# A change to a kernel

A Trainium2 kernel in Tile. Each change is traced through the code before it is run; then its result is given, and at the end why.

## The inputs

From the reference program:

~~~python
D_MODEL = 1024
BATCH = 1
SEQ = 256
DEPTH = 2
GRID_W = 64
CTX_LEN = 256
N_EVEN = (DEPTH + 1) // 2
N_ODD = DEPTH // 2
N_MOD = 6
EPS = 1e-6
FOURIER_HEADS = 4
FOURIER_HEAD_DIM = D_MODEL // 8
FOURIER_WIDTH = FOURIER_HEADS * FOURIER_HEAD_DIM
CONV_HEADS = 4
CONV_WIDTH = D_MODEL // 2
CONV_K = 3
EVEN_IN = FOURIER_WIDTH + 3 * CONV_WIDTH
EVEN_MIX = FOURIER_WIDTH + CONV_WIDTH
POOL_WINDOWS = (2, 4, 8, 16)
POOL_GROUPS = 4
POOL_GROUP_DIM = D_MODEL // 8
POOL_WIDTH = POOL_GROUPS * POOL_GROUP_DIM
HEAD_DIM = 64
N_Q_HEADS = (D_MODEL // 2) // HEAD_DIM
N_KV_HEADS = N_Q_HEADS // 4
Q_PER_KV = N_Q_HEADS // N_KV_HEADS
ATTN_WIDTH = N_Q_HEADS * HEAD_DIM
KV_WIDTH = N_KV_HEADS * HEAD_DIM
ODD_IN = POOL_WIDTH + ATTN_WIDTH + 2 * KV_WIDTH
ODD_MIX = POOL_WIDTH + ATTN_WIDTH
WINDOW = 128
BLOCK = 128
ROPE_THETA = 10000.0
N_EXPERTS = 16
N_GROUPS = 4
EXPERTS_PER_GROUP = N_EXPERTS // N_GROUPS
TOP_K = 2
D_EXPERT = D_MODEL // 2
_drawn_inputs = setup_inputs
def setup_inputs(seed: int = 0) -> dict:
    key = jax.random.key(seed)
    ks = jax.random.split(key, 24)
    f32 = jnp.float32
    nrm = lambda k, shape, s: jax.random.normal(k, shape, f32) * s
    D = D_MODEL
    return {
        "x": nrm(ks[0], (BATCH, SEQ, D), 1.0),
        "c": nrm(ks[1], (BATCH, D), 1.0),
        "ctx": nrm(ks[2], (BATCH, CTX_LEN, D), 1.0),
        "c_ctx": nrm(ks[3], (D,), 1.0),
        "ada_w": nrm(ks[4], (DEPTH, D, N_MOD * D), 0.5 * D ** -0.5),
        "ada_b": nrm(ks[5], (DEPTH, N_MOD * D), 0.02),
        "norm_mix_g": 1.0 + nrm(ks[6], (DEPTH, D), 0.02),
        "norm_ffn_g": 1.0 + nrm(ks[7], (DEPTH, D), 0.02),
        "even_w_in": nrm(ks[8], (N_EVEN, D, EVEN_IN), D ** -0.5),
        "even_conv_w": nrm(ks[9], (N_EVEN, CONV_K, CONV_WIDTH), CONV_K ** -0.5),
        "even_w_out": nrm(ks[10], (N_EVEN, EVEN_MIX, D), EVEN_MIX ** -0.5),
        "odd_w_in": nrm(ks[11], (N_ODD, D, ODD_IN), D ** -0.5),
        "odd_pool_w": nrm(ks[12], (N_ODD, POOL_GROUPS, POOL_GROUP_DIM, POOL_GROUP_DIM), POOL_GROUP_DIM ** -0.5),
        "odd_pool_scale": 1.0 + nrm(ks[13], (N_ODD, POOL_WIDTH), 0.02),
        "odd_sink": nrm(ks[14], (N_ODD, N_Q_HEADS), 0.5),
        "odd_w_out": nrm(ks[15], (N_ODD, ODD_MIX, D), ODD_MIX ** -0.5),
        "router_w": nrm(ks[16], (D, N_EXPERTS), D ** -0.5),
        "router_b": nrm(ks[17], (N_EXPERTS,), 0.01),
        "moe_w_gate": nrm(ks[18], (DEPTH, N_EXPERTS, D, D_EXPERT), D ** -0.5),
        "moe_w_up": nrm(ks[19], (DEPTH, N_EXPERTS, D, D_EXPERT), D ** -0.5),
        "moe_w_down": nrm(ks[20], (DEPTH, N_EXPERTS, D_EXPERT, D), D_EXPERT ** -0.5),
        "final_g": 1.0 + nrm(ks[21], (D,), 0.02),
    }
def setup_inputs(seed=0):
    import zlib
    import numpy as np
    out = dict(_drawn_inputs(seed))
    spreads = {}
    factors = {}
    for name, (base, spread) in spreads.items():
        noise = np.random.default_rng([zlib.crc32(name.encode()), seed]).standard_normal(out[name].shape)
        drawn = base * np.exp(spread * noise) if base else spread * noise
        out[name] = __import__('jax').numpy.asarray(drawn.astype(out[name].dtype))
    for name, factor in factors.items():
        out[name] = (out[name] * factor).astype(out[name].dtype)
    return out
~~~

## The kernel

This version passes the check below. Parts that the changes do not touch are left out, as marked.

~~~python
import math
from contextlib import ExitStack
import concourse.bass as bass
import concourse.tile as tile
from concourse import mybir
from concourse.bass import ds
from concourse._compat import with_exitstack
from concourse.masks import make_identity
F32 = mybir.dt.float32
F32R = mybir.dt.float32r
I32 = mybir.dt.int32
AF = mybir.ActivationFunctionType
OP = mybir.AluOpType
AX = mybir.AxisListType
D = 1024
KD = 8
# ... lines 17 to 21 left out
CAP = 128
# ... lines 23 to 26 left out
NPRE = 2
NPIECE = 5
NAHEAD = 4
NPOOL = 10
NPIN = 4
NTMP = 4
BH = 2
# ... lines 34 to 40 stand in the diff
    def _at(self, j, k):
        w = self.width
        n = 1024 // w
        t = self.pieces[k // n][j]
        return t[:, (k % n) * w:(k % n + 1) * w]
    def h(self, k):
        return self._at(0, k)
    def l(self, k):
        return self._at(1, k)
class Stream:
    def __init__(self, tc, ring, nring, npiece):
        self.tc, self.nc, self.ring = tc, tc.nc, ring
        self.nring, self.npiece = nring, npiece
        self.src, self.key, self.split = [], [], []
        self.tiles, self.parts = {}, {}
# ... lines 56 to 58 left out
        self.free = []
# ... lines 60 to 63 left out
        self.after = {}
        self.upto2 = 0
        self.upto = 1 << 30
    def add(self, key, parts, split):
        i = len(self.key)
        self.key.append(key)
        self.src.append(parts)
        self.split.append(split)
        if split:
# ... lines 73 to 89 left out
    def _release(self, i):
        self.tiles.pop(i)
        o = self.owner.pop(i)
        if o[1]:
            self.free.append(o)
        self.load()
    def _prep(self):
        while self.made < len(self.queue) and self.made - self.freed < self.npiece:
# ... lines 98 to 112 left out
            self.parts.setdefault(i, []).append((hi, lo))
# ... lines 114 to 116 left out
    def take(self, key, width=512):
        i = self.taken
        assert self.key[i] == key, (self.key[i], key)
        self.taken += 1
        if self.split[i]:
            self._prep()
            assert len(self.parts[i]) == 2, (key, self.made, self.freed)
            return Parts(self.parts[i], width)
        return self.tiles[i]
    def half(self):
        self.freed += 1
        self._prep()
    def done(self, i=None):
        i = self.taken - 1 if i is None else i
        if self.split[i]:
            self.parts.pop(i)
            self.freed += 1
            self._prep()
        else:
            self._release(i)
            self._prep()
@with_exitstack
def backbone(ctx: ExitStack, tc: tile.TileContext, I, out, dbg=None):
    nc = tc.nc
    dbg = dbg or {}
    V, S, G, T, Q = nc.vector, nc.scalar, nc.gpsimd, nc.tensor, nc.sync
    cp = ctx.enter_context(tc.tile_pool(name="cp", bufs=1))
    ring = ctx.enter_context(tc.tile_pool(name="ring", bufs=1))
    sm = ctx.enter_context(tc.tile_pool(name="sm", bufs=2))
    rs = ctx.enter_context(tc.tile_pool(name="rs", bufs=1))
    psum = ctx.enter_context(tc.tile_pool(name="psum", bufs=1, space=bass.MemoryType.PSUM))
    dram = ctx.enter_context(tc.tile_pool(name="dram", bufs=1, space=bass.MemoryType.DRAM))
    def phase(name):
        return tc.tile_pool(name=name, bufs=1, reuse_waits="tile")
    def mm_t():
        return psum.tile([128, 512], F32, name="mm", tag="mm", bufs=4)
    def y_t():
        return psum.tile([128, 512], F32, name="yp", tag="yp", bufs=2)
    def tr_t():
        return psum.tile([128, 512], F32, name="tr", tag="tr", bufs=2)
# ... lines 157 to 159 left out
    st = Stream(tc, ring, RING, NPIECE)
    def add_sq(key, w, r0, c0, split=True):
        st.add(key, [(lambda t: t, w[r0:r0 + 512, c0:c0 + 512].rearrange("(k p) f -> p k f", p=128))], split)
    def add_ada(l, i, half):
        for s in range(2):
            add_sq(("ada", l, i, half), I["ada_w"][l], s * 512, i * D + half * 512, False)
# ... lines 166 to 168 left out
    def add_quarter(l, i, q):
        v = I["ada_w"][l][:, i * D + q * 256:i * D + q * 256 + 256].rearrange("(k p) f -> p k f", p=128)
        st.add(("adaq", l, i, q), [(lambda t: t.rearrange("p a b -> p (a b)").rearrange("p (k f) -> p k f", f=256), v)],
               False)
    ewi, ewo = I["even_w_in"][0], I["even_w_out"][0]
    owi, owo = I["odd_w_in"][0], I["odd_w_out"][0]
    EV = (0, 1024, 1536, 512)
    def add_ei(b, s):
# ... lines 177 to 184 stand in the diff
        if q == 0:
            add_ei(1, 0)
            add_ei(0, 0)
    add_ei(0, 1)
    add_ei(1, 1)
    EO = [("ei", 2, 0), ("ei", 2, 1), ("ei", 3, 0), ("ei", 3, 1), ("eo", 0, 0), ("eo", 0, 1), ("eo", 1, 0), ("eo", 1, 1)]
    a_it = iter(ADA_EVEN)
    def some(it, n):
        return [next(it) for _ in range((1, 2, 1, 2, NEVEN > 6, NEVEN > 7, NEVEN > 8, NEVEN > 9)[n])]
    for n, (kind, b, s) in enumerate(EO):
        for p in some(a_it, n):
            add_ada(*p)
# ... lines 197 to 200 left out
    for p in ADA_ROUTE:
        add_ada(*p)
    SOLO = [plan.count("S") for plan in PLAN]
    UNITS = []
    for plan, n in zip(PLAN, SOLO):
        solo, pairs = iter(range(n)), iter(range(n, NE, 2))
        UNITS.append([(next(solo),) if x == "S" else (lambda p: (p, p + 1))(next(pairs)) for x in plan])
    ids = [cp.tile([1, NE], I32, name=f"ids{l}") for l in range(2)]
    which = {}
    def expert(l, p):
        if p < 2:
            return slice(p, p + 1)
# ... lines 213 to 233 left out
    for p in ADA_ODD[:NPRE]:
        add_ada(*p)
    add_cols(("oq",), owi, 512)
    st.add(("okv",), [(lambda t: t.rearrange("p a b -> p (a b)").rearrange("p (k f) -> p k f", f=256),
                       owi[:, 1024:1280].rearrange("(k p) f -> p k f", p=128))], True)
    add_cols(("op",), owi, 0)
    for p in ADA_ODD[NPRE:]:
        add_ada(*p)
    for half in range(2):
        add_sq(("oo", half), owo, 0, half * 512)
# ... lines 244 to 251 stand in the diff
    small = ExitStack()
    vp = small.enter_context(phase("vp"))
    vc = vp.tile([16, 128], F32, name="vc")
    S.dma_start(vc[0:8], I["c"].rearrange("b (k p) -> (b k) p", p=128))
    S.dma_start(vc[8:16], I["c_ctx"].rearrange("(k p) -> k p", p=128))
    H = [cp.tile([128, D], F32, name=f"H{c}", tag=f"H{c // 2}", bufs=2) for c in range(4)]
    def load_h(c):
        src = (I["x"], I["ctx"])[c // 2][0]
        Q.dma_start(H[c], src[(c % 2) * 128:(c % 2) * 128 + 128])
    load_h(0)
    load_h(1)
    csm = cp.tile([128, C_SEND], F32, name="csm")
    v1 = vp.tile([128, 128], F32, name="v1")
    for t, src in ((csm, I["k_small"]), (v1[0:96], I["ada_b"].rearrange("l (k p) -> (l k) p", p=128)),
# ... lines 266 to 273 left out
    rw = cp.tile([128, KD, NE], F32, name="rw")
# ... lines 275 to 279 left out
    sel2 = csm[:, C_SEL:C_SEL + 2]
    iop = csm[:, C_IOP:C_IOP + 1]
    idk = csm[:, C_IDT:C_IDT + 4]
    rk4 = csm[:, C_RK:C_RK + 4]
    thr = csm[:, C_THR:C_THR + 4]
    iop2 = csm[:, C_IO2:C_IO2 + 1]
# ... lines 286 to 291 stand in the diff
    V.memset(mhalf, -0.5)
    dum = cp.tile([128, 1], F32, name="dum")
    c1 = cp.tile([128, 128], F32, name="c1")
    c2 = cp.tile([128, 16], F32, name="c2")
    sT = cp.tile([128, KD, 32], F32, name="sT")
    V.memset(sT, 0.0)
    ps = tr_t()
    T.transpose(ps[:, 0:16], vc, idt[0:16, 0:16])
    for j in range(2):
        S.activation(sT[:, :, j], ps[:, 8 * j:8 * j + 8], AF.Silu)
    ps = tr_t()
    T.transpose(ps[:, 0:128], v1, idt)
    V.tensor_copy(c1, ps[:, 0:128])
    idr = cp.tile([128, 128], F32R, name="idr")
    V.tensor_copy(idr, idt)
    small.close()
# ... lines 308 to 310 left out
    def flush():
        while pend:
            pend.pop(0)()
    def ada(l, i, half):
        pa = y_t()
        for s in range(2):
            t = st.take(("ada", l, i, half))
            for j in range(4):
                T.matmul(pa[32 * j:32 * j + 32, :], sT[:, s * 4 + j, :], t[:, j, :],
                         start=(s == 0), stop=(s == 1), skip_group_check=True)
            st.done()
        finish(l, i, half * 4, 4, pa)
    def ada_quarter(l, i, q):
        pa = y_t()
        t = st.take(("adaq", l, i, q)).rearrange("p a b -> p (a b)").rearrange("p (k f) -> p k f", f=256)
        for k in range(KD):
# ... lines 327 to 329 left out
        st.done()
        finish(l, i, q * 2, 2, pa)
    def finish(l, i, k, n, pa):
        part = sm.tile([128, 512], F32, name="part", tag="part", bufs=2)
        S.activation(part[:, 0:n * 128], pa[:, 0:n * 128], AF.Copy)
        flush()
        def fin():
            pc = tr_t()
# ... lines 338 to 343 left out
            if i in (1, 4):
                gc = c1[:, 96 + 8 * l:104 + 8 * l] if i == 1 else c2[:, 8 * l:8 * l + 8]
                V.scalar_tensor_tensor(m, m, 1.0, gc[:, k:k + n, None].to_broadcast([128, n, 2]),
                                       op0=OP.add, op1=OP.mult)
        pend.append(fin)
    def rows(l, i0, i1, ns):
        n = (i1 - i0) * 8
        for s in range(ns):
            pt = tr_t()
            T.transpose(pt[0:n, 0:128], mcol[l][:, i0 * 8:i1 * 8, s], idt)
            rt = sm.tile([32, 128], F32, name="rowt", tag="rowt", bufs=1)
            S.copy(rt[0:n], pt[0:n, 0:128])
            Q.dma_start(mrow[l][s, i0 * 8:i1 * 8], rt[0:n])
    def spread(dst, l, i, s):
        Q.dma_start(dst, mrow[l][s, i * 8:i * 8 + 8].rearrange("k d -> (k d)").partition_broadcast(128))
# ... lines 359 to 362 left out
        S.activation(junk, h, AF.Square, scale=1.0 / 32, accum_out=ss)
# ... lines 364 to 368 left out
        G.tensor_tensor(r, r, mhalf, op=OP.pow)
        return r
    def mm3(o, lh, ll, rh, rl, first, last):
        T.matmul(o, lh, rh, start=first, stop=False)
        T.matmul(o, lh, rl, start=False, stop=False)
        T.matmul(o, ll, rh, start=False, stop=last)
    def split(hi, lo, x, eng):
        i = S.activation(hi, x, AF.Copy)
        eng.tensor_sub(lo, x, hi.bitcast(F32))
        return i
# ... lines 379 to 381 left out
    def route(nch, raw, r, bias):
# ... lines 383 to 388 left out
        st.after[S] = S.activation(aff, lg, AF.Sigmoid).ins
# ... lines 390 to 414 left out
        V.tensor_reduce(mx, gs, axis=AX.X, op=OP.max)
# ... lines 416 to 419 left out
        V.tensor_reduce(mx, og, axis=AX.X, op=OP.max)
# ... lines 421 to 424 left out
        comb = t3(16, "comb")
        V.tensor_mul(comb, oh, aff)
        ws = rs.tile([128, nch], F32, name="ws", tag="ws")
        V.tensor_reduce(ws, comb, axis=AX.X, op=OP.add)
# ... lines 429 to 431 left out
    def positions(nch, oh, n):
# ... lines 433 to 437 left out
        pm = rs.tile([128, nch, n], F32, name="posm", tag="posm")
# ... lines 439 to 452 left out
        for hf in range(2):
# ... lines 454 to 461 left out
    fd = dram.tile([512, D], F32, name="fd")
    with phase("even") as ep:
# ... lines 464 to 467 left out
        def t4k(name, tag, bufs=2):
            return ep.tile([128, D], F32, name=name, tag=tag, bufs=bufs)
        vf = ep.tile([16, 128], F32, name="vf")
        xsb = big("xs", "X").rearrange("p k f -> p (k f)")
        xs = [xsb[:, c * D:(c + 1) * D] for c in range(4)]
# ... lines 473 to 476 left out
        xT = big("xT", "XT")
# ... lines 478 to 537 left out
        st.npiece = 1
# ... lines 539 to 541 left out
        st.npiece = NPIECE
# ... lines 543 to 648 left out
        st.upto = st.key.index(("g", 0, 0)) - 1
# ... lines 650 to 652 left out
        def ffn_in(c):
            s = c // 2
            f = t4k("f", "z")
            for hf in range(2):
                hs = slice(hf * 512, hf * 512 + 512)
# ... lines 658 to 668 left out
        for half in range(2):
            banks = [mm_t() for _ in range(4)]
            hs = slice(half * 512, half * 512 + 512)
            for s in range(2):
# ... lines 673 to 679 left out
                for j in range(1 if s else 2):
                    for c in range(4):
                        cs = slice(c * 128, c * 128 + 128)
                        for k in (range(4) if s else (2 * j, 2 * j + 1)):
                            kk = s * 4 + k
                            mm3(banks[c], mTh[:, kk, cs], mTl[:, kk, cs], w.h(k), w.l(k), kk == 0, kk == 7)
                        if s == 1:
                            add_mod(t2k("am"), H[c][:, hs], banks[c], m2b[c // 2][:, hs], V if half else G)
                            if half:
                                r0.append(rstd_of(H[c], late[:, 0:1024]))
# ... lines 690 to 695 left out
                st.done()
        for c in range(4):
            dump(f"h_even_{c}", H[c])
        m = logits(3)
        ffn_in(2)
        st.npiece, st.limit = 0, st.key.index(("g", 0, 0)) + NAHEAD
        ffn_in(3)
        oh, og, comb = route(4, lg, r0, [lgb[:, c // 2] for c in range(4)])
        pm, pos_m = positions(4, oh, 16)
        dump("f0", fd)
        dump("comb0", comb)
    def mm_unit(o, l, n, name, xh, xl, s, first, last, between=()):
        u = UNITS[l][n]
        w = [st.take((name, l, p)) for p in u]
        i = st.taken - len(u)
        for k in range(4):
            kk = s * 4 + k
            if len(u) == 1:
                mm3(o, xh[:, kk], xl[:, kk], w[0].h(k), w[0].l(k), first and k == 0, last and k == 3)
            else:
                for h in range(2):
                    hs = slice(h * 64, h * 64 + 64)
                    T.matmul(o[hs], xh[:, kk, hs].bitcast(F32), w[h][:, k], start=first and k == 0, stop=last and k == 3,
# ... lines 719 to 721 left out
            if k == 3:
                for h in range(len(u)):
                    st.done(i + h)
# ... lines 725 to 727 left out
    def gu(name, l, n, xh, xl, at={}):
        pp = mm_t()
        def run(fs):
            return lambda: [f() for f in fs]
        for s in range(2):
            mm_unit(pp, l, n, name, xh, xl, s, s == 0, s == 1, [run(at.get(s * 2 + j, ())) for j in range(2)])
        return pp
    def down(pool, l, n, hh, hl, yh, yl):
        for half in range(2):
            pp = y_t()
            mm_unit(pp, l, n, "d", hh, hl, 0, True, True)
            hs = slice(half * 512, half * 512 + 512)
            split(yh[:, hs], yl[:, hs], pp, V)
    def order(l, pool, nch, oh):
        pk = tr_t()
        for c in range(nch):
            T.matmul(pk[0:16, 0:16], one[:, 0:16], oh[:, c], start=(c == 0), stop=(c == nch - 1))
        t16 = lambda n, name: pool.tile([16, n], F32, name=name, tag=name)
        key, kd, kc, place, over, cap = t16(16, "key"), t16(16, "kd"), t16(1, "kc"), t16(1, "place"), t16(1, "over"), t16(1, "cap")
        V.scalar_tensor_tensor(key, pk[0:16, 0:16], 32.0, kb[0:16], op0=OP.mult, op1=OP.add)
        V.tensor_mul(kd, key, idt[0:16, 0:16])
        V.tensor_reduce(kc, kd, axis=AX.X, op=OP.add)
# ... lines 750 to 755 stand in the diff
        V.tensor_scalar(perm, ior[0:16, 0:16], place, None, op0=OP.is_equal)
        pt = tr_t()
        T.matmul(pt[0:1, 0:16], eid[0:16], perm, start=True, stop=True)
        V.tensor_copy(ids[l], pt[0:1, 0:16])
        return perm, cap, over
    def arrange(l, pool, nch, perm, pm, comb, tag):
        n = nch * 128
        pmT = pool.tile([16, n], F32, name="pmT", tag=tag, bufs=2)
        pt = tr_t()
        for c in range(nch):
            T.transpose(pt[0:16, c * 128:(c + 1) * 128], pm[:, c], idt)
        V.tensor_copy(pmT, pt[0:16, 0:n])
        pt = tr_t()
# ... lines 769 to 772 left out
        pt = tr_t()
        for c in range(nch):
            T.transpose(pt[0:16, c * 128:(c + 1) * 128], comb[:, c], idt)
        cbT = pool.tile([16, n], F32, name="cbT", tag=tag, bufs=2)
        V.tensor_copy(cbT, pt[0:16, 0:n])
        pt = tr_t()
# ... lines 779 to 782 left out
        pt = tr_t()
# ... lines 784 to 787 left out
    def spread_ranks(u, rT, n):
        m = 128 // len(u)
        pb = tr_t()
        if len(u) == 1:
            T.matmul(pb[:, 0:n], idr[0:16, u[0]:u[0] + 1].to_broadcast([16, 128]), rT, start=True, stop=True)
        else:
            for h in range(2):
                T.matmul(pb[h * m:h * m + m, 0:n], idt[0:16, u[h]:u[h] + 1].to_broadcast([16, m]), rT.bitcast(F32),
                         start=True, stop=True, skip_group_check=True)
        return pb[:, 0:n], iop if len(u) == 1 else iop2
    def hidden(pool, pg, pu, w):
        sg = pool.tile([128, 512], F32, name="sg", tag="sg", bufs=2)
        S.activation(sg, pg, AF.Silu)
        V.scalar_tensor_tensor(sg, sg, w, pu, op0=OP.mult, op1=OP.mult)
        return sg
    def hid_T(pool, hid, pair):
        pt = tr_t()
        for q in range(4):
            T.transpose(pt[:, q * 128:(q + 1) * 128], hid[:, q * 128:(q + 1) * 128], idt)
# ... lines 807 to 810 left out
        hl = pool.tile([128, 4, 128], F32R, name="hl", tag="hl", bufs=1)
        p4 = pt.rearrange("p (k t) -> p k t", k=4)
        S.activation(hh, p4, AF.Copy)
        V.tensor_sub(hl, p4, hh.bitcast(F32))
        return hh, hl
    def overflow(l, pool, nch, pm, comb, cap, over, load_m5, m5, chunk, tag):
        pt = tr_t()
        T.transpose(pt[0:1, 0:16], over, idt[0:16, 0:16])
        m1 = pool.tile([1, 1], F32, name="ovs", tag="ovs")
        V.tensor_reduce(m1, pt[0:1, 0:16], axis=AX.X, op=OP.max)
        mi = pool.tile([1, 1], I32, name="ovi", tag="ovi")
        V.tensor_scalar(mi, m1, -float(CAP), 0.0, op0=OP.add, op1=OP.max)
        reg = nc.values_load(mi[0:1, 0:1], min_val=0, max_val=1024)
        def body():
# ... lines 825 to 827 left out
            V.tensor_scalar(ce, cap, float(CAP), None, op0=OP.add)
            pc = tr_t()
            T.matmul(pc[:, 0:16], ce.to_broadcast([16, 128]), idt[0:16, 0:16], start=True, stop=True)
            V.tensor_copy(cov[:, 0], pc[:, 0:16])
            for c in reversed(range(nch)):
# ... lines 833 to 841 stand in the diff
                        k = hf * 4 + q
                        T.transpose(pt[:, q * 128:(q + 1) * 128], f[:, k * 128:(k + 1) * 128], idt)
                    V.tensor_copy(fT[:, hf * 4:hf * 4 + 4].rearrange("p k t -> p (k t)"), pt)
                with tc.For_i(0, NE, 1) as e:
                    pg, pu = mm_t(), mm_t()
                    for k in range(KD):
                        for pp, wn, wt in ((pg, "moe_w_gate", "hh"), (pu, "moe_w_up", "hl")):
                            w = pool.tile([128, 512], F32, name="ov_w", tag=wt, bufs=1)
                            S.dma_start(w, I[wn][l, ds(e, 1), k * 128:(k + 1) * 128, :].rearrange("a p f -> (a p) f"))
                            T.matmul(pp, fT[:, k], w, start=(k == 0), stop=(k == KD - 1))
                    sg = pool.tile([128, 512], F32, name="ov_sg", tag="sg", bufs=2)
                    S.activation(sg, pg, AF.Silu)
                    V.tensor_mul(sg, sg, pu)
                    hT = pool.tile([128, 512], F32, name="ov_hT", tag="sg", bufs=2)
                    pt = tr_t()
                    for q in range(4):
                        T.transpose(pt[:, q * 128:(q + 1) * 128], sg[:, q * 128:(q + 1) * 128], idt)
                    V.tensor_copy(hT, pt)
                    py = [y_t(), y_t()]
                    for q in range(4):
                        for hf in range(2):
                            w = pool.tile([128, 512], F32, name="ov_wd", tag=("hh", "hl")[hf], bufs=1)
                            S.dma_start(w, I["moe_w_down"][l, ds(e, 1), q * 128:(q + 1) * 128,
                                                           hf * 512:(hf + 1) * 512].rearrange("a p f -> (a p) f"))
                            T.matmul(py[hf], hT[:, q * 128:(q + 1) * 128], w, start=(q == 0), stop=(q == 3))
                    for hf in range(2):
                        hs = slice(hf * 512, hf * 512 + 512)
                        t = pool.tile([128, 512], F32, name="ov_t", tag="amt", bufs=2)
                        V.scalar_tensor_tensor(t, py[hf], cov[:, c, ds(e, 1)], m5(c)[:, hs], op0=OP.mult, op1=OP.mult)
                        V.tensor_add(H[c][:, hs], H[c][:, hs], t)
        with tc.If(reg > 0):
            body()
    with phase("moe0") as mp:
        xT = {}
# ... lines 876 to 882 stand in the diff
        new_xT(0)
        xg = [mp.tile([128, D], F32, name=f"xg{j}") for j in range(2)]
        st.more(NTMP, lambda: mp.tile([128, 4, 512], F32, name="w", tag="y8", bufs=4), False)
        st.load()
        for t in xg:
            G.memset(t, 0.0)
        def id_weights(name, cw, n):
            t = mp.tile([128, 4, n, 4], F32R, name=name)
# ... lines 891 to 895 left out
        ranks, idw = pm, id_weights("idw2", comb, 2)
        units = UNITS[0]
        NU = len(units)
        def slots(n):
            u = units[n]
            w = 128 // len(u)
            se = mp.tile([128, 4, 128], F32R, name="se", tag="se", bufs=1)
            pp = tr_t()
            for h, p in enumerate(u):
                hs = slice(h * w, h * w + w)
                for c in range(4):
                    V.tensor_scalar(se[:, c, hs], ior[:, 0:w], ranks[:, c, p:p + 1], None, op0=OP.is_equal)
                for c in range(4):
                    T.matmul(pp[hs, 0:4], se[:, c, hs].bitcast(F32), idw[:, c, p].bitcast(F32), start=(c == 0), stop=(c == 3),
                             skip_group_check=True)
            V.tensor_scalar(sli[:, n:n + 1], pp[:, 0:1], OFF, None, op0=OP.add)
            return V.tensor_reduce(slw[:, n:n + 1], pp[:, 1:3], axis=AX.X, op=OP.add)
        def gather(e):
            return G.indirect_dma_start(out=xg[e % 2], out_offset=None, in_=fd,
                                 in_offset=bass.IndirectOffsetOnAxis(ap=sli[:, e:e + 1], axis=0),
                                 bounds_check=511, oob_is_err=False)
        def xpose(e, hf):
            if hf == 0 and e:
                new_xT(e)
            xh, xl = xT[e]
            pt = tr_t()
            for q in range(4):
                k = hf * 4 + q
                T.transpose(pt[:, q * 128:(q + 1) * 128], xg[e % 2][:, k * 128:(k + 1) * 128], idt)
            fs = slice(hf * 4, hf * 4 + 4)
            if xl is None:
                (V.tensor_copy if hf else S.copy)(xh[:, fs].bitcast(F32).rearrange("p k t -> p (k t)"), pt)
            else:
                split(xh[:, fs], xl[:, fs], pt.rearrange("p (k t) -> p k t", k=4), V)
        slots(0)
        gather(0)
        with tc.issue_after(m.ins):
            for p in ADA_ROUTE[:NA1]:
                ada(*p)
        with tc.issue_after(pos_m.ins):
            for p in ADA_ROUTE[NA1:]:
                ada(*p)
            flush()
        def spread_m5():
            for s in range(2):
# ... lines 941 to 947 stand in the diff
        st.after[G] = g1.ins
        st.upto2 = st.key.index(("g", 0, 0)) + NPIN
        for i in range(st.loaded, st.key.index(("g", 0, 0)) + NPOOL):
            st.behind[i] = g1
        st.load()
        spread_m5()
        warm(AF.Silu)
        xpose(0, 0)
        xpose(0, 1)
        ranks, combS, ranksT = arrange(0, mp, 4, perm, pm, comb, "amt")
        st.limit = st.key.index(("g", 1, UNITS[1][2][0]))
# ... lines 959 to 962 left out
        seT = {}
        def slotsT(n):
            pb, io = spread_ranks(units[n], ranksT, 512)
            if n not in seT:
                t = mp.tile([128, 2, 512], F32R, name="seT", tag="seT", bufs=2)
                i = n - (n + NU) % 2
                seT[i], seT[i + 1] = t[:, 0], t[:, 1]
            V.tensor_scalar(seT[n], pb, io, None, op0=OP.is_equal)
        ys = {}
        def down0(n, hh, hl):
            t = mp.tile([128, 2, D], F32R, name="y8", tag="y8", bufs=4)
            ys[n] = (t[:, 0], t[:, 1])
            down(mp, 0, n, hh, hl, *ys[n])
        def combine_unit(ns, c, half, late=False):
            hs = slice(half * 512, half * 512 + 512)
            pp = mm_t()
            i = 0
            for n in ns:
                for t in ys[n]:
                    T.matmul(pp, seT[n][:, c * 128:(c + 1) * 128], t[:, hs], start=(i == 0), stop=(i == 2 * len(ns) - 1))
                    i += 1
            am = mp.tile([128, 512], F32, name="am", tag="amt", bufs=2)
            if late:
                S.copy(am, pp)
                G.tensor_mul(am, am, m5b[:, c // 2, hs])
                G.tensor_add(H[c][:, hs], H[c][:, hs], am)
            else:
                add_mod(am, H[c][:, hs], pp, m5b[:, c // 2, hs], V if ns[-1] == NU - 1 else G)
        work = []
        def more(n):
            for _ in range(n):
                if work:
                    work.pop(0)()
        def combine(ns, cs=range(4)):
            for c in cs:
                for half in range(2):
                    work.append(lambda c=c, half=half: combine_unit(ns, c, half))
        hT = {}
        def hidT(n, hid):
            hT[n] = hid_T(mp, hid, len(units[n]) == 2)
        n4 = -(-(NU - 4) // 4)
        cuts = [(NU - 4) * j // n4 for j in range(n4 + 1)]
        pg = gu("g", 0, 0, *xT[0])
        for n in range(NU):
# ... lines 1007 to 1011 left out
            if n + 1 < NU:
                at[0].append(lambda: xpose(n + 1, 0))
                at[2].append(lambda: xpose(n + 1, 1))
            at[1].append(lambda: slotsT(n))
            if n + 3 < NU:
                at[3].append(lambda: (slots(n + 3), gather(n + 3)))
            pu = gu("u", 0, n, *xT.pop(n), at)
            hid = hidden(mp, pg, pu, slw[:, n:n + 1])
            if n == NU - 1:
                combine(range(NU - 4, NU - 1), (0, 1))
            if n + 1 < NU:
                at = {p: [lambda: more(1)] for p in range(4)}
                at[2].append(lambda: hidT(n, hid))
                pg = gu("g", 0, n + 1, *xT[n + 1], at)
            else:
                more(8)
                hidT(n, hid)
        st.npiece = NPIECE - 1
        down0(NU - 1, *hT.pop(NU - 1))
        combine([NU - 1], (0, 1))
        more(4)
        xo = {}
        def odd_x(c, x):
            r = rstd_of(H[c], x.bitcast(F32) if c < 2 else x, S)
            S.activation(x.bitcast(F32) if c < 2 else x, H[c], AF.Copy, scale=r)
            xo[c] = x
        for c in range(2):
            t = ("whi", "wlo")[c]
            odd_x(c, ring.tile([128, D], F32R, name=f"x{c}", tag=t, bufs=NPIECE))
        for c in (2, 3):
            for half in range(2):
# ... lines 1043 to 1051 stand in the diff
            return op.tile([128, 512], F32, name=name, tag="t2k", bufs=3)
        aA = [a4k(f"a{p}{c}", F32R) for c in range(2) for p in "hl"]
        xX = [t4k(f"x{c}") for c in (2, 3)] + [t4k("qr"), t4k("qT")]
        band = op.tile([128, 2, 4, 256], F32, name="band")
        aA += [a4k(f"a{p}{c}", F32R) for c in (2, 3) for p in "hl"]
        rope = op.tile([128, 2, 2, 64], F32, name="rope")
# ... lines 1058 to 1067 left out
        for p in ADA_ODD[:NPRE]:
            ada(*p)
        aT = []
        def odd_a(c):
            s = c // 2
            ah, al = (t.rearrange("p (k t) -> p k t", k=KD) for t in aA[2 * c:2 * c + 2])
            for hf in range(2):
                pt = tr_t()
                for q in range(4):
                    k = hf * 4 + q
                    T.transpose(pt[:, q * 128:(q + 1) * 128], xo[c].bitcast(F32)[:, k * 128:(k + 1) * 128], idt)
                a = t2k("aT").rearrange("p (k t) -> p k t", k=4)
                fs = slice(hf * 4, hf * 4 + 4)
                for q in range(4):
                    k = hf * 4 + q
                    V.tensor_scalar(a[:, q], pt[:, q * 128:(q + 1) * 128], mcol[1][:, 8 + k, s:s + 1],
                                    mcol[1][:, k, s:s + 1], op0=OP.mult, op1=OP.add)
                i = split(ah[:, fs], al[:, fs], a, G if c >= 2 and hf else V)
            aT.append((ah, al))
# ... lines 1087 to 1092 left out
        st.npiece = NPIECE
        small_loads()
        def rope_to(dst, pp, c, nh):
# ... lines 1096 to 1106 left out
            G.tensor_add(dst, t1[:, :n], t2[:, :n])
        def lat_block(key, between=()):
            banks = [mm_t(), mm_t()]
            for s in range(2):
                w = st.take(key)
                for k in range(4):
                    kk = s * 4 + k
                    for c in range(2):
                        mm3(banks[c], aT[c][0][:, kk], aT[c][1][:, kk], w.h(k), w.l(k), kk == 0, kk == 7)
                    if k == 1:
                        st.half()
                st.done()
# ... lines 1119 to 1149 left out
        pt = tr_t()
# ... lines 1151 to 1158 left out
        def pool_group(g):
            pp = tr_t()
# ... lines 1161 to 1164 left out
            def f():
                p2 = tr_t()
                T.matmul(p2[:, 0:256], pw[:, g], t, start=True, stop=True)
                V.tensor_scalar(t, p2[:, 0:256], c1[:, 124 + g:125 + g], None, op0=OP.mult)
                split(mT[0][0][:, g], mT[0][1][:, g], t, G)
# ... lines 1170 to 1172 left out
        def scores(b, c):
            mx = op.tile([128, 2], F32, name="mx", tag="mx", bufs=3)
            sps = []
            for v in range(2):
                sp = mm_t()
                hs = slice(v * 64, v * 64 + 64)
                T.matmul(sp, qT[hs, c, b * 128:(b + 1) * 128], kT[hs, :], start=True, stop=True)
                sps.append(sp)
            for v in range(2):
                ks = slice(128, 256) if b == 0 else slice(0, 128)
                V.tensor_add(sps[v][:, ks], sps[v][:, ks], mask[:, b])
                V.tensor_reduce(mx[:, v:v + 1], sps[v], axis=AX.X, op=OP.max)
            sk = snk[:, c:c + 5:4]
            nm = op.tile([128, 2], F32, name="nm", tag="nm", bufs=3)
            V.scalar_tensor_tensor(nm, mx, sc, sk, op0=OP.mult, op1=OP.max)
            V.tensor_scalar(nm, nm, -1.0, None, op0=OP.mult)
# ... lines 1189 to 1192 left out
            p = a4k("p").rearrange("p (v t) -> p v t", v=2)
# ... lines 1194 to 1197 left out
            for v in range(2):
                V.tensor_scalar(p[:, v], p[:, v], den[:, v:v + 1], None, op0=OP.mult)
            PN[b, c] = p
        ob = {}
        def attend(b, c):
            p = PN.pop((b, c))
            if c == 0:
                ob[b] = y_t()
            for v in range(2):
                pt = tr_t()
                for q in range(4):
                    T.transpose(pt[:, q * 128:(q + 1) * 128], p[:, v, q * 128:(q + 1) * 128], idt)
                pT = op.tile([128, 4, 128], F32, name="pTT", tag="pTT", bufs=2)
                (S.copy if v else V.tensor_copy)(pT.rearrange("p k t -> p (k t)"), pt)
                hs = slice(v * 64, v * 64 + 64)
                for q in range(4):
                    T.matmul(ob[b][hs, c * 128:(c + 1) * 128], vv[:, q, hs], pT[:, q], start=(q == 0), stop=(q == 3),
                             skip_group_check=True)
            if c == 3:
                bs = slice(b * 128, b * 128 + 128)
                split(mT[1][0][:, :, bs], mT[1][1][:, :, bs], ob[b].rearrange("p (c t) -> p c t", c=4), V)
        units = [(b, c) for b in range(2) for c in range(4)]
        scores(*units[0])
        ada_it = iter(ADA_ODD[NPRE:])
        for n, u in enumerate(units):
            if n + 1 < len(units):
                scores(*units[n + 1])
            if n < 4:
                f = pool_group(n)
# ... lines 1227 to 1237 stand in the diff
        spread(b3b, 1, 3, 0)
        rws, lgb = router_setup(1, op, 1)
        banks = [[mm_t() for _ in range(2)] for _ in range(2)]
        for j, key in enumerate(("oo", "ooa")):
            for half in range(2):
                hs = slice(half * 512, half * 512 + 512)
                w = st.take((key, half))
                for k in range(4):
                    for c in range(2):
                        cs = slice(c * 128, c * 128 + 128)
                        mm3(banks[half][c], mT[j][0][:, k, cs], mT[j][1][:, k, cs], w.h(k), w.l(k),
                            j == 0 and k == 0, j == 1 and k == 3)
                    if k == 1:
                        st.half()
                st.done()
# ... lines 1253 to 1259 stand in the diff
            dump(f"h_odd_{c}", H[c])
# ... lines 1261 to 1277 stand in the diff
        st.more(EXTRA, lambda: mp.tile([128, 4, 512], F32, name="w", tag="w", bufs=EXTRA))
        st.load()
        m5b = mp.tile([128, D], F32, name="m5b1")
        spread(m5b, 1, 5, 0)
        units = UNITS[1]
        NU = len(units)
        ranks, cw, ranksT = pm, comb, None
        xT, slw, sgT = {}, {}, {}
        def gather1(n):
            u = units[n]
            w = 128 // len(u)
            sg = mp.tile([128, 2, 128], F32R, name="sgm", tag="sgm", bufs=2)
            for c in range(2):
                for h, p in enumerate(u):
                    V.tensor_scalar(sg[:, c, h * w:h * w + w], ior[:, 0:w], ranks[:, c, p:p + 1], None, op0=OP.is_equal)
            xh = mp.tile([128, KD, 128], F32R, name="xh1", tag="xh", bufs=2)
            xl = mp.tile([128, KD, 128], F32R, name="xl1", tag="xl", bufs=2) if len(u) == 1 else None
            for hf in range(2):
                pt = tr_t()
                for q in range(4):
                    ks = slice((hf * 4 + q) * 128, (hf * 4 + q) * 128 + 128)
                    i = 0
                    for c in range(2):
                        for part in (fh[c][:, ks], fl[:, c, ks]):
                            T.matmul(pt[:, q * 128:(q + 1) * 128], part, sg[:, c], start=(i == 0), stop=(i == 3))
                            i += 1
                fs = slice(hf * 4, hf * 4 + 4)
                if xl is None:
                    (V.tensor_copy if hf else S.copy)(xh[:, fs].bitcast(F32).rearrange("p k t -> p (k t)"), pt)
                else:
                    split(xh[:, fs], xl[:, fs], pt.rearrange("p (k t) -> p k t", k=4), V)
            xT[n] = (xh, xl)
            pw_ = tr_t()
            p = u[0]
            for c in range(2):
                T.matmul(pw_[:, 0:2], sg[:, c].bitcast(F32), cw[:, c, p:p + 2], start=(c == 0), stop=(c == 1))
            t = mp.tile([128, 1], F32, name="slw1", tag="slw1", bufs=2)
            for h in range(len(u)):
                hs = slice(h * w, h * w + w)
                V.tensor_copy(t[hs], pw_[hs, h:h + 1])
            slw[n] = t
        def slotsT1(n):
            pb, io = spread_ranks(units[n], ranksT, 256)
            t = mp.tile([128, 256], F32R, name="sgT", tag="sgT", bufs=2)
            V.tensor_scalar(t, pb, io, None, op0=OP.is_equal)
# ... lines 1323 to 1329 stand in the diff
                for half in range(2):
                    hs = slice(half * 512, half * 512 + 512)
                    pp = mm_t()
                    for i, t in enumerate(ys[n]):
# ... lines 1334 to 1362 stand in the diff
            V.scalar_tensor_tensor(o, H[c], r, gfb, op0=OP.mult, op1=OP.mult)
            Q.dma_start(out[0, c * 128:(c + 1) * 128], o)
def constants():
    import numpy as np
    f = np.float32
# ... lines 1368 to 1372 left out
    small = np.zeros((128, C_SEND), f)
    for c in range(2):
        small[:, C_SEL + c] = p % 32 == c
    small[:, C_IOP] = p + 1
    for c in range(4):
        small[:, C_IDT + c] = p + 128 * c - OFF
    small[:, C_RK:C_RK + 4] = 4 - np.arange(4)
    small[:, C_THR:C_THR + 4] = 2 - np.arange(4)
# ... lines 1381 to 1386 stand in the diff
    mask = np.stack([np.where(p[None, :] <= p[:, None], 0, NEG), np.where(p[:, None] <= p[None, :], 0, NEG)], 1)
    n = np.arange(256)
    an = 2 * np.pi * (np.outer(n, n) % 256) / 256
    k_dft = np.stack([np.cos(an) / 16, -np.sin(an) / 16], 0).reshape(2, 2, 128, 256).transpose(2, 0, 1, 3)
    band = np.zeros((256, 4, 256))
# ... lines 1392 to 1405 left out
    out = {"k_cst": cst, "k_small": small, "k_dftd": dftd, "k_dft": k_dft, "k_mask": mask, "k_band": band,
# ... lines 1407 to 1412 left out
def kernel(**inputs):
# ... lines 1414 to 1426 left out
    for i, (shape, dtype) in enumerate(_OUTS):
        dt = _mybir.dt.from_np(_np.dtype(dtype))
        outs.append(nc.dram_tensor(f"out_{i}_dram", shape, dt, kind="ExternalOutput").ap())
# ... lines 1430 to 1433 left out
~~~

## The check

Each version is built for the chip and then run in the instruction-level simulator with its race detector on. The run must end, and the outputs must be finite and agree with the reference within bounds. A version can fail by a data race, a semaphore race, a deadlock, NaN or inf, wrong values, a read of memory that it has not written, or a refusal by the build. The simulator fills memory that was never written with NaN and refuses most reads of bytes that still belong to an earlier tile. Tile gives a tile its slot at its first write; tiles of one tag take their slots in the order in which the code first writes them, while other ready work may be reordered; a deadlock over slots is found when the kernel is built.

## Change 1, to the kernel above

~~~diff
--- before.py
+++ after.py
@@ -34,7 +34,7 @@
 NA1 = 2
 FSPLIT = ((0, 1), (0, 1), (0, 1), (0, 1))
 C_TRI, C_ONE, C_IOR, C_END = 0, 128, 256, 384
-C_SEL, C_IOP, C_IDT, C_RK, C_THR, C_IO2, C_EID, C_KBE, C_KB, C_SEND = 0, 2, 3, 7, 11, 15, 16, 17, 18, 34
+C_SEL, C_IOP, C_IDT, C_RK, C_THR, C_IO2, C_EID, C_KBE, C_KB, C_MC, C_SEND = 0, 2, 3, 7, 11, 15, 16, 17, 18, 34, 36
 class Parts:
     def __init__(self, pieces, width):
         self.pieces, self.width = pieces, width
@@ -177,8 +177,7 @@
         add_sq(("ei", b), ewi, s * 512, EV[b])
     ADA_EVEN = [(0, i, h) for i in (2, 3, 4, 5) for h in range(2)] + [(1, 1, 0), (1, 1, 1), (1, 0, 0)][:NEVEN - 8]
     ADA_ROUTE = [(1, 1, 0), (1, 1, 1), (1, 0, 0), (1, 0, 1)][NEVEN - 8:]
-    ADA_ODD = [(1, i, h) for i in (3, 4, 2) for h in range(2)]
-    ADA_ROUTE1 = [(1, 5, 0), (1, 5, 1)]
+    ADA_ODD = [(1, i, h) for i in (3, 4, 2, 5) for h in range(2)]
     for q in range(4):
         for i in (1, 0):
             add_quarter(0, i, q)
@@ -244,8 +243,6 @@
     for half in range(2):
         v = owo[512:1024, half * 512:half * 512 + 512].rearrange("(j c d) n -> j d c n", j=2, c=4)
         st.add(("ooa", half), [((lambda t, j=j: t[j * 64:(j + 1) * 64]), v[j]) for j in range(2)], True)
-    for p in ADA_ROUTE1:
-        add_ada(*p)
     add_moe(1)
     idt = cp.tile([128, 128], F32, name="idt")
     make_identity(nc, idt)
@@ -286,6 +283,7 @@
     eid = csm[:, C_EID:C_EID + 1]
     kbe = csm[:, C_KBE:C_KBE + 1]
     kb = csm[:, C_KB:C_KB + 16]
+    more_cap = csm[:, C_MC:C_MC + 2]
     epst = cp.tile([128, 1], F32, name="epst")
     V.memset(epst, EPS)
     mhalf = cp.tile([128, 1], F32, name="mhalf")
@@ -750,6 +748,7 @@
         V.tensor_scalar(kd, key, kc, None, op0=OP.is_ge)
         V.tensor_reduce(place, kd, axis=AX.X, op=OP.add)
         V.tensor_scalar(cap, place, SOLO[l] + 0.5, -CAP / 2, op0=OP.is_gt, op1=OP.mult)
+        V.tensor_add(cap, cap, more_cap[0:16, l:l + 1])
         V.tensor_scalar(over, kc, kbe[0:16], 1.0 / 32, op0=OP.subtract, op1=OP.mult)
         V.tensor_sub(over, over, cap)
         perm = t16(16, "perm")
@@ -833,9 +832,9 @@
                 V.tensor_tensor(cov[:, c], pm[:, c], cov[:, 0], op=OP.is_gt)
             V.tensor_mul(cov, cov, comb)
             for c in range(nch):
-                f = pool.tile([128, D], F32, name="ov_f", tag=tag, bufs=2)
+                f = pool.tile([128, D], F32, name="ov_f", tag=tag[0], bufs=2)
                 chunk(c, f)
-                fT = pool.tile([128, KD, 128], F32, name="ov_fT", tag=tag, bufs=2)
+                fT = pool.tile([128, KD, 128], F32, name="ov_fT", tag=tag[1], bufs=2)
                 for hf in range(2):
                     pt = tr_t()
                     for q in range(4):
@@ -876,7 +875,7 @@
         def new_xT(n):
             pair = len(UNITS[0][n]) == 2
             xT[n] = tuple(None if pair and t == "xl" else mp.tile([128, KD, 128], F32R, name=t, tag=t, bufs=2)
-                          for t in ("xh", "xl"))
+                          for t in ("xh", "xh"))
         slw = mp.tile([128, 16], F32, name="slw")
         sli = mp.tile([128, 16], I32, name="sli")
         m5b = mp.tile([128, 2, D], F32, name="m5b")
@@ -941,7 +940,7 @@
                 spread(m5b[:, s], 0, 5, s)
         perm, cap, over = order(0, mp, 4, oh)
         overflow(0, mp, 4, pm, comb, cap, over, spread_m5, lambda c: m5b[:, c // 2],
-                 lambda c, t: S.dma_start(t, fd[c * 128:(c + 1) * 128]), "seT")
+                 lambda c, t: S.dma_start(t, fd[c * 128:(c + 1) * 128]), ("seT", "seT"))
         st.after[V] = slots(1).ins
         g1 = gather(1)
         st.npiece, st.limit, st.upto = NPIECE, st.key.index(("g", 0, UNITS[0][2][0])), 1 << 30
@@ -1043,9 +1042,10 @@
                 combine_unit(range(NU - 4, NU), c, half, True)
     fp = ctx.enter_context(phase("fp"))
     fl = fp.tile([128, 2 * D + 32], F32R, name="fl")[:, 0:2 * D].rearrange("p (c f) -> p c f", c=2)
+    def x_t(name, dt=F32):
+        return fp.tile([128, D], dt, name=name, tag="X", bufs=4)
     with phase("odd") as op:
-        def t4k(name):
-            return op.tile([128, D], F32, name=name, tag="X", bufs=4)
+        t4k = x_t
         def a4k(name, dt=F32):
             return op.tile([128, D], dt, name=name, tag="A", bufs=8)
         def t2k(name):
@@ -1227,11 +1227,11 @@
             attend(*u)
             if n < 4:
                 f()
-            if n < 6 - NPRE:
+            if n < 8 - NPRE:
                 ada(*next(ada_it))
             if n == 6:
                 flush()
-                rows(1, 2, 5, 1)
+                rows(1, 2, 6, 1)
         m2b, s4b, b3b = a4k("m2b"), t4k("s4b"), t4k("b3b")
         spread(m2b, 1, 2, 0)
         spread(s4b, 1, 4, 0)
@@ -1253,7 +1253,7 @@
                 if j:
                     for c in range(2):
                         add_mod(t2k("am"), H[c][:, hs], banks[half][c], m2b[:, hs], V if half else G)
-        fh = []
+        fh, fT = [], []
         lg = y_t()
         r1 = []
         for c in range(2):
@@ -1261,17 +1261,21 @@
             r = rstd_of(H[c], a4k("junk"))
             r1.append(r)
             raw_logits(H[c], a4k("hT").rearrange("p (k t) -> p k t", k=KD), lg[:, c * 16:c * 16 + 16], rws[:, 0])
-            f = t4k("f")
+            f = a4k("f")
             V.scalar_tensor_tensor(f, H[c], r, s4b, op0=OP.mult, op1=OP.mult)
             V.tensor_add(f, f, b3b)
             dump(f"f1_{c}", f)
             fh.append(cp.tile([128, D], F32R, name=f"fh{c}", tag="H1", bufs=2))
             split(fh[c], fl[:, c], f, G)
+            fT.append(tuple(x_t(f"f{p}{c}", F32R).rearrange("p (k t) -> p k t", k=KD) for p in "hl"))
+            for hf in range(2):
+                pt = tr_t()
+                for q in range(4):
+                    k = hf * 4 + q
+                    T.transpose(pt[:, q * 128:(q + 1) * 128], f[:, k * 128:(k + 1) * 128], idt)
+                fs = slice(hf * 4, hf * 4 + 4)
+                split(fT[c][0][:, fs], fT[c][1][:, fs], pt.rearrange("p (k t) -> p k t", k=4), V)
         oh, og, comb = route(2, lg, r1, [lgb[:, 0]] * 2)
-        for p in ADA_ROUTE1:
-            ada(*p)
-        flush()
-        rows(1, 5, 6, 1)
         pm, pos_m = positions(2, oh, 16)
         dump("comb1", comb)
     with phase("moe1") as mp:
@@ -1323,7 +1327,7 @@
             sgT[n] = t
         ys = {}
         def down1(n, hh, hl):
-            ys[n] = [mp.tile([128, D], F32R, name=f"{t}1", tag=t, bufs=2) for t in ("yh", "yl")]
+            ys[n] = [x_t(f"{t}1", F32R) for t in ("yh", "yl")]
             down(mp, 1, n, hh, hl, *ys[n])
         def combine1(n):
             for c in range(2):
@@ -1334,29 +1338,61 @@
                         T.matmul(pp, sgT[n][:, c * 128:(c + 1) * 128], t[:, hs], start=(i == 0), stop=(i == 1))
                     am = mp.tile([128, 512], F32, name="am", tag="amt", bufs=2)
                     add_mod(am, H[c][:, hs], pp, m5b[:, hs], V if n == NU - 1 else G)
+        def dense(os, name, xs, s, first, last):
+            w = st.take((name, 1, 0))
+            for k in range(4):
+                for o, (xh, xl) in zip(os, xs):
+                    mm3(o, xh[:, s * 4 + k], xl[:, s * 4 + k], w.h(k), w.l(k), first and k == 0, last and k == 3)
+                if k == 1:
+                    st.half()
+            st.done()
+        pgs, pus = ([mm_t(), mm_t()] for _ in range(2))
+        for s in range(2):
+            dense(pgs, "g", fT, s, s == 0, s == 1)
         perm, cap, over = order(1, mp, 2, oh)
-        overflow(1, mp, 2, pm, comb, cap, over, lambda: spread(m5b, 1, 5, 0), lambda c: m5b,
-                 lambda c, t: V.tensor_add(t, fh[c].bitcast(F32), fl[:, c].bitcast(F32)), "yh")
         st.limit = 1 << 30
         st.load()
-        gather1(0)
+        for s in range(2):
+            dense(pus, "u", fT, s, s == 0, s == 1)
+        gather1(1)
         ranks, cw, ranksT = arrange(1, mp, 2, perm, pm, comb, "amt")
-        pg = gu("g", 1, 0, *xT[0])
-        for n in range(NU):
-            if n:
+        hTs = []
+        for c in range(2):
+            sg = mp.tile([128, 512], F32, name="sg", tag="sg", bufs=2)
+            S.activation(sg, pgs[c], AF.Silu)
+            V.tensor_mul(sg, sg, pus[c])
+            pt = tr_t()
+            for q in range(4):
+                T.transpose(pt[:, q * 128:(q + 1) * 128], sg[:, q * 128:(q + 1) * 128], idt)
+            t = x_t("hid", F32R).rearrange("p (j k t) -> p j k t", j=2, k=4)
+            split(t[:, 0], t[:, 1], pt.rearrange("p (k t) -> p k t", k=4), V)
+            hTs.append((t[:, 0], t[:, 1]))
+        pg = gu("g", 1, 1, *xT[1])
+        for half in range(2):
+            hs = slice(half * 512, half * 512 + 512)
+            pys = [y_t(), y_t()]
+            dense(pys, "d", hTs, 0, True, True)
+            for c in range(2):
+                am = mp.tile([128, 512], F32, name="am", tag="amt", bufs=2)
+                V.scalar_tensor_tensor(am, pys[c], comb[:, c, 0:1], m5b[:, hs], op0=OP.mult, op1=OP.mult)
+                G.tensor_add(H[c][:, hs], H[c][:, hs], am)
+        for n in range(1, NU):
+            if n > 1:
                 down1(n - 1, *hid_T(mp, hid, len(units[n - 1]) == 2))
             pu = gu("u", 1, n, *xT[n])
             hid = hidden(mp, pg, pu, slw[n])
             slotsT1(n)
-            if n:
+            if n > 1:
                 combine1(n - 1)
             if n + 1 < NU:
                 gather1(n + 1)
                 pg = gu("g", 1, n + 1, *xT[n + 1])
         down1(NU - 1, *hid_T(mp, hid, len(units[-1]) == 2))
-        gfb = mp.tile([128, D], F32, name="gfb", tag="yl", bufs=2)
+        gfb = mp.tile([128, D], F32, name="gfb", tag="xl", bufs=2)
         Q.dma_start(gfb, I["final_g"].partition_broadcast(128))
         combine1(NU - 1)
+        overflow(1, mp, 2, pm, comb, cap, over, lambda: None, lambda c: m5b,
+                 lambda c, t: V.tensor_add(t, fh[c].bitcast(F32), fl[:, c].bitcast(F32)), ("xh", "xh"))
         for c in range(2):
             o = mp.tile([128, D], F32, name="o", tag="xh", bufs=2)
             r = rstd_of(H[c], o)
@@ -1381,6 +1417,7 @@
     small[:, C_IO2] = p % 64 + 1
     small[:, C_EID] = p
     small[:, C_KB:C_KB + 16] = np.where(np.arange(16) < 2, 2.0 ** (17 - np.arange(16)), -np.arange(16))
+    small[0, C_MC + 1] = CAP
     small[:16, C_KBE] = small[0, C_KB:C_KB + 16]
     ang = 2 * np.pi * (np.outer(p, p) % 128) / 128
     dftd = np.concatenate([np.cos(ang), np.sin(ang)], 1) / math.sqrt(128)
~~~

### Trace

**Step 1. The hunks in order.**
- a. `C_MC` = 34, `C_SEND` 34→36: `csm` gains two columns.
- b. `ADA_ODD` grows to 8 entries; `ADA_ROUTE1` and its stream entries go.
- c. `more_cap` is a view of `csm`; `order` gains `tensor_add(cap, cap, more_cap[0:16, l:l+1])`.
- d. `overflow` takes a pair of tags.
- e. `new_xT` iterates `("xh", "xh")` instead of `("xh", "xl")`: tag `xh` in pool `moe0`, `bufs=2`.
- f. The layer-0 overflow call passes `("seT", "seT")`.
- g. Tag `X` (4 slots of 4 KiB) moves from `op` to `fp` through `x_t`.
- h. The attention loop runs `ada` for `n < 6`; `rows(1, 2, 6, 1)`.
- i. `f` moves to tag `A`; new `fT` tiles on `X`, with transposes through `tr`.
- j. `down1` outputs move to `X`.
- k. New `dense` path for expert 0 of layer 1: tags `mm`, `yp`, `tr`, `sg`, `X`, `amt`; the loop starts at unit 1.
- l. `gfb` moves to `xl`; the layer-1 overflow moves to the end with `("xh", "xh")`.
- m. `small[0, C_MC + 1] = CAP`.

**Step 2. Hunk e, what is built.** The line is `None if pair and t == "xl" else mp.tile(..., name=t, tag=t, bufs=2) for t in ("xh", "xh")`. No `t` equals `"xl"` any more. Every unit, solo or pair, now gets two tiles, both on tag `xh`, which has two slots. Before, a solo unit took one of two `xh` slots and one of two `xl` slots, so two units could be live together. In `xpose`, `xl is None` is never true, so `split(xh[:, fs], xl[:, fs], ...)` writes both tiles of every unit.

**Step 3. Hunk e, values for a pair.** `mm_unit` reads only `xh[:, kk, hs].bitcast(F32)` for a pair. That was the full fp32 copy; it is now the hi half from `S.activation(hi, x, AF.Copy)` into F32R, with lo dropped. This could lose precision. How much the F32R write rounds, the Trainium skill does not say. It matters only if the kernel runs.

**Step 4. Hunk e, slots, first trip.** `xpose(0, 0)` writes xT[0][0] into slot A and xT[0][1] into slot B. Both slots of `xh` are taken. `pg = gu("g", 0, 0, *xT[0])` reads them. Trip n = 0 then registers `at[0].append(lambda: xpose(n + 1, 0))` and calls `gu("u", 0, n, *xT.pop(n), at)`.

`gu` runs s = 0 (kk 0..3) with callbacks `at[0]`, `at[1]`, and s = 1 (kk 4..7) with `at[2]`, `at[3]`. The lines firing `between` (725 to 727) are left out. They lie inside `mm_unit`, so `at[0]` fires during s = 0, before the s = 1 matmuls are traced.

`xpose(1, 0)` calls `new_xT(1)`, transposes into a `tr` tile P1 and splits into xT[1]. Those writes need a free `xh` slot. Slot A is released only after the last reader of xT[0][0], the u-matmul at kk = 7.

**Step 5. Is that wait a cycle or merely a stall?** Tile may reorder ready work, so the split can be held back while the s = 1 matmuls run. The question is whether those matmuls depend on anything stuck behind the split.
- Tag `tr` has two slots. P1 holds one until the split has read it.
- `slotsT(0)` takes P2 in `spread_ranks`; its reader `tensor_scalar(seT[n], pb, ...)` does not need `xh`, so P2 frees once `seT` has a slot.
- `xpose(1, 1)` takes P3, also read only by a split into xT[1]. Both `tr` slots are now stuck.
- `slots(3)` needs a further `tr` tile and waits; `gather(3)` waits behind it.
- The s = 1 matmuls write `pp`, an `mm` tile already given its slot at s = 0, and read xT[0] and the weights.

The weights decide. For a solo unit they are `whi`/`wlo` pieces made by `_prep`, with at most `NPIECE` = 5 outstanding and two per `take`. The pieces for s = 1 of "u" need slots freed by earlier g and u matmuls, none of which needs xT[1]. The engines making them sit in lines 98 to 112, left out. On pure dataflow the kk = 7 matmul can run, slots A and B free, and the split proceeds.

**Step 6. Testing step 5 against ordering edges.** The printed `issue_after` blocks cover only `ada`. In the printed lines `st.after` and `st.behind` name `slots(1)`, `g1` and the sigmoid, all earlier than the split. No printed edge puts an s = 1 matmul behind the split. A middle trip n repeats the pattern: xT[n+1] waits for u(n) to end, `g(n+1)` waits for xT[n+1]. `down0` and `hidT` need `tr` slots, traced after P3 and freed with it. The last trip makes no new xT. The printed lines give lost overlap, no cycle.

**Step 7. Tag X (g, i, j, k).** In the odd phase the order is x2, x3, qr, qT, U, s4b, b3b, then fh0, fl0, fh1, fl1.
- s4b and b3b reuse slots of dead tiles. Two others are free or dead.
- c = 0: the two fT[0] tiles take those two.
- c = 1: `f` is on `A`, and `scalar_tensor_tensor(f, H[c], r, s4b)` and `tensor_add(f, f, b3b)` are the last reads. Both slots release before fT[1] is split. Moving `f` off `X` closes this.
- In moe1, `hid` tiles wait for fT, last read by `dense(pus, "u")`. ys[1] takes the other two slots; ys[2] waits for `dense(pys, "d")`. ys[n] is last read by `combine1(n)`, traced before `down1(n+1)`.

**Step 8. PSUM in the dense path.** pgs and pus take all four `mm` banks. `gu("g", 1, 1)` needs a fifth, freed by `S.activation(sg, pgs[0], Silu)`, which is traced earlier. `order`, `gather1` and `arrange` use only `tr`. Each mm3 group has its own bank with `start` on its first matmul. `pys` frees after the `scalar_tensor_tensor`, which has one PSUM input.

**Step 9. Stream and values.** `dense` takes g, g, u, u, then `gu` takes g of unit 1, then d, d of unit 0. The old loop took the same order. `w.h` needs unit 0 to be solo; `PLAN` is left out. `expert` is static for p < 2, so g can precede `order`. `comb[:, c, 0:1]` weights expert 0 for all tokens. `more_cap` adds 128 to its cap in layer 1, so its overflow threshold is 256, the token count; column 34 is zero for layer 0. `csm` is wholly loaded from `k_small`.

**Step 10. Ada and the tail.** Eight entries less `NPRE` = 2 leave six, run at n = 0..5 and flushed at n = 6. `rows(1, 2, 6, 1)` has n = 32, which fits `rowt` [32, 128]. `m5b` is spread after it. `gfb` on `xl` is 4 KiB as before. The overflow's `f` and `fT` take both `xh` slots after all xh1 readers, and `o` follows.

**Step 11. Space.** During odd, `X` only changes pool. During moe1, four `X` slots replace `yh` and `yl`, 16 KiB each way. moe0 loses `xl`.

**Step 12. Weighing.** No slot cycle follows from the printed lines, though step 5 is tight. The certain change in arithmetic is step 3: layer-0 pairs multiply hi only. The hi/lo scheme throughout the kernel indicates that hi alone is coarser than fp32, but gate and up inputs rounded once should shift outputs modestly, against bounds that are not stated. The forecast is a pass. The riskiest access is the split into xT[n+1], closed by the kk = 7 matmul needing nothing from it; a build deadlock and wrong values rank next.

Verdict before the run: it passes the check (chance of passing: 57 in 100).

### Result

The version passed the check.

## Why change 1 passed

A near version deadlocked:

~~~text
DeadlockException: Deadlock detected!
Tile ov_fT_8685 (needed by I-8673, BassTileConditionalBlock from kernel.py::871) is waiting for a slot of tag 'xl' of pool 'moe1' (bufs=2); only 1 of that tag's slots is held (by gfb_8627), but this control-flow block can't start until as many are free as its body uses.
If the tiles on a line above must be live at the same time, raise bufs= for their tag or give some of them another tag.
  line 1467, in kernel: with _tile.TileContext(nc, schedule_with_timeline_sim=True) as tc:
~~~

From that version to this one:

~~~diff
--- before.py
+++ after.py
@@ -876,5 +876,5 @@
             pair = len(UNITS[0][n]) == 2
             xT[n] = tuple(None if pair and t == "xl" else mp.tile([128, KD, 128], F32R, name=t, tag=t, bufs=2)
-                          for t in ("xh", "xl"))
+                          for t in ("xh", "xh"))
         slw = mp.tile([128, 16], F32, name="slw")
         sli = mp.tile([128, 16], I32, name="sli")
@@ -1393,5 +1393,5 @@
         combine1(NU - 1)
         overflow(1, mp, 2, pm, comb, cap, over, lambda: None, lambda c: m5b,
-                 lambda c, t: V.tensor_add(t, fh[c].bitcast(F32), fl[:, c].bitcast(F32)), ("xh", "xl"))
+                 lambda c, t: V.tensor_add(t, fh[c].bitcast(F32), fl[:, c].bitcast(F32)), ("xh", "xh"))
         for c in range(2):
             o = mp.tile([128, D], F32, name="o", tag="xh", bufs=2)
~~~

The tightest place is the layer-1 `overflow` call, now moved below the `gfb` load. Its body makes `ov_f` and `ov_fT` inside `tc.If(reg > 0)`. The deciding rule comes from the message: the block cannot start until as many slots of a tag are free as its body uses.

`gfb` sits on tag `xl` (`bufs=2`) and is read only by the final `V.scalar_tensor_tensor(o, H[c], r, gfb, ...)`, which reads `H[c]` after the block adds into it. So `gfb` holds one `xl` slot across the whole block. The near version passed `("xh", "xl")`, putting `ov_fT` on `xl`. The body's loop over `nch` = 2 chunks makes two such tiles. The message shows the block waiting with one of the two slots free, so it needs both, and one stays with `gfb` until the block ends. That is the cycle the message names; found at build, it gives no program.

With `("xh", "xh")` the body leaves `xl` alone. The other line that differs, in `new_xT`, belongs to pool `moe0` and does not touch the tag of pool `moe1` that the message names. Both `xh` slots free after the last u-matmuls read `xh1`, and `o` is written only after the block. Each chunk needs `ov_f` and `ov_fT` live together, two tiles in two slots. In the kernel before the change the call stood ahead of the loop, on `yh`, before `gfb` was loaded.

The trace in hindsight. Step 6 is false in one point: it says `down0` needs `tr` slots, but `down0` takes a `y8` tile and `down` takes `yp` tiles through `y_t()`; of the two it names, only `hidT` uses `tr`. This did not affect the result. Step 10 decided it: "The overflow's `f` and `fT` take both `xh` slots after all xh1 readers, and `o` follows". It checked `gfb` only for size and missed that `gfb` holds an `xl` slot across the block, which is why the body must stay off `xl`. Step 12 ranked the xT[n+1] split as riskiest instead. The pass settles the build deadlock feared in steps 5 and 6 and, for these inputs in the simulator, the precision doubt of step 3; F32R rounding on a chip is not run. Steps 4 to 6 rested on left-out lines (`between`, `_prep`), step 9 on the left-out `PLAN`, step 7 on the left-out lines of the odd phase for when `qr` is last read.

To carry over. When a `tc.If` block is moved later or its tile tags change, list for each tag its body uses the tiles written before the block and read after it. Those slots stay held, and the block starts only when as many slots are free as the body uses for the tiles that it first writes.
